# Batched product of attention weights and values over 96 heads

A Trainium2 kernel in Tile, and a series of changes to it. Each change is traced through the code, then its result is given.

The kernel multiplies 96 weight matrices of 1024 by 1024 by 1024 by 64 value matrices, taking the heads in 24 groups of four and each group in two units. GpSimd DMAs cast the weights to bf16 into the two `abf` buffers, and the tensor engine transposes them as fp32 words that hold two bf16 values each; the vector and scalar engines copy these out of PSUM into `at`. The tensor engine then lays the values out through `spread`, accumulates the products in `po`, and transposes `ot` back into `px`, from where the scalar engine, with the vector engine's help for the last unit, fills the ten-slot `osb` ring that DMAs store. The first values are loaded as fp32 by `nc.sync` into `v32`, which is slots 8 and 9 of `osb`, and the vector engine casts them into `vr`. Each engine has its own instruction stream inside one `tile_critical` block, and explicit semaphores supply all of the ordering between them.

## The reference

~~~python
import numpy as np
def setup_inputs():
    batch, n_heads, seq, head_dim = 8, 12, 1024, 64
    return {
        "attn_weights": np.random.randn(batch, n_heads, seq, seq).astype(np.float32),
        "v": np.random.randn(batch, n_heads, seq, head_dim).astype(np.float32),
    }
def reference(attn_weights: np.ndarray, v: np.ndarray) -> np.ndarray:
    return np.einsum('bhqs,bhsd->bhqd', attn_weights, v).astype(np.float32)
import numpy as _np_drawn
_drawn = setup_inputs
def setup_inputs():
    _np_drawn.random.seed(5946337)
    return _drawn()
~~~

## The kernel

This version passes the check below.

~~~python
from contextlib import ExitStack
import concourse.bass as bass
import concourse.tile as tile
from concourse import bass_utils, mybir
from concourse.bass import ds, ts
from concourse._compat import with_exitstack
@with_exitstack
def kernel_body(
    ctx: ExitStack,
    tc: tile.TileContext,
    attn_weights: bass.AP,
    v: bass.AP,
    out: bass.AP,
):
    nc = tc.nc
    fp32 = mybir.dt.float32
    bf16 = mybir.dt.bfloat16
    PE, DVE, ACT = (getattr(mybir.EngineType, x) for x in ("PE", "DVE", "Activation"))
    B, H, Q, S = attn_weights.shape
    D = v.shape[-1]
    NH = B * H
    P = 128
    VH = 4
    VP = P // VH
    G = Q // VP // 2
    GH = G // 2
    HP = P // 2
    KW = S // (2 * P)
    SB = S // P
    VB = S // VP // SB
    NV = NH // VH
    NU = 2 * NV
    BURST = 8
    HELD_FROM = NV - 8
    BY_SYNC = NV - 4
    RING = 5
    NO = 2 * RING
    HALVED = (0, NU - 2, NU - 1)
    def slot(q):
        return q % NO
    attn_q = attn_weights.rearrange("b (hq four) (p r) s -> (b hq) (four p) (r s)", four=VH, p=VP)
    out_q = out.rearrange("b (hq four) (p r) d -> (b hq) (four p) (r d)", four=VH, p=VP)
    out_2 = out.rearrange("b h q d -> (b h) q d").rearrange(
        "(hq two four) (p r) d -> hq (four p) two (r d)", two=2, four=VH, p=VP
    )
    v_2 = v.rearrange("b h q d -> (b h) q d").rearrange(
        "(hq two four) (p r) d -> hq (four p) two (r d)", two=2, four=VH, p=VP
    )
    def on_dve(g):
        return g % 8 in (0, 2, 4, 5, 7)
    def count_of(g):
        return sum(on_dve(x) == on_dve(g) for x in range(g + 1))
    PER_DVE = sum(on_dve(g) for g in range(G))
    PER_ACT = G - PER_DVE
    with tc.tile_critical(no_gpsimd_drain=True):
        sem = tc.alloc_semaphore
        sb = lambda name, shape, dt: nc.alloc_sbuf_tensor(name, shape, dt).ap()
        ident = sb("ident", [P, P], fp32)
        spread = sb("spread", [P, VB, P], bf16)
        abf = [sb(f"abf{i}", [P, G, S], bf16) for i in range(2)]
        at = sb("at", [P, G, KW, P, 2], bf16)
        vr = sb("vr", [P, 2, VB, SB * D], bf16)
        vbf = sb("vbf", [P, SB, VH, D], bf16)
        ot = sb("ot", [P, GH, P], fp32)
        osb = sb("osb", [P, NO, 2 * G, D], fp32)
        v32 = osb[:, ds(NO - 2, 2)].rearrange("p n r d -> p (n r d)")
        bank = [nc.alloc_psum_tensor(f"bank{i}", [P, 512], fp32).ap() for i in range(8)]
        pt = [b.rearrange("p (k j) -> p k j", k=KW) for b in bank[:4]]
        po = bank[4:6]
        px = bank[6:8]
        s_abf = [sem(f"s_abf{i}") for i in range(2)]
        s_second = {n: sem(f"s_second{n}") for n in HALVED}
        s_v0, s_v = sem("s_v0"), sem("s_v")
        s_osb, s_held, s_end = sem("s_osb"), sem("s_held"), sem("s_end")
        s_t = {True: sem("s_t_dve"), False: sem("s_t_act")}
        s_sp = [sem("s_sp_dve"), sem("s_sp_act")]
        s_m = [sem("s_m_dve"), sem("s_m_act")]
        s_back = sem("s_back")
        s_cp = [sem(f"s_cp{g}") for g in range(G - 4)]
        s_last = [sem("s_last_dve"), sem("s_last_act")]
        s_ot = [sem(f"s_ot{h}") for h in range(2)]
        s_vbf = [sem(f"s_vbf{h}") for h in range(2)]
        s_out, s_fin = sem("s_out"), [sem("s_fin0"), sem("s_fin1")]
        s_memset, s_const, s_vr = sem("s_memset"), sem("s_const"), sem("s_vr")
        s_half, s_free = sem("s_half"), sem("s_free")
        pe = nc.tensor
        def transpose_g(a, g, n):
            if g >= 4:
                pe.wait_ge(s_cp[g - 4], n)
            words = a[:, g].bitcast(fp32).rearrange("p (c k) -> p k c", k=KW)
            for k in range(KW):
                last = pe.matmul(
                    out=pt[g % 4][:, k],
                    lhsT=words[:, k],
                    rhs=ident,
                    is_transpose=True,
                    start=(k == 0),
                    stop=(k == KW - 1),
                )
            last.then_inc(s_t[on_dve(g)])
        def spread_v(two, banks):
            for h, ps in enumerate(banks):
                rows = ds(h * VP, VP)
                for b in range(VB):
                    last = pe.matmul(
                        out=ps,
                        lhsT=spread[rows, b],
                        rhs=vr[rows, two, b],
                        start=(b == 0),
                        stop=(b == VB - 1),
                    )
                last.then_inc(s_sp[h % 2])
        def transpose_back(parts=((0, 4, px[0]), (4, 4, px[1]))):
            for j0, jn, ps in parts:
                for j in range(jn):
                    last = pe.matmul(
                        out=ps[:, ds(j * P, P)],
                        lhsT=ot[:, j0 + j],
                        rhs=ident,
                        is_transpose=True,
                        start=(j == 0),
                        stop=(j == jn - 1),
                    )
                last.then_inc(s_back)
        def multiply(outs, h, half):
            n = 0
            for kw in range(KW):
                for par in range(2):
                    last = pe.matmul(
                        out=outs,
                        lhsT=vbf[:, 2 * kw + par, h],
                        rhs=at[:, ds(half * GH, GH), kw, ds(h * VP, VP), par],
                        start=(n == 0),
                        stop=(n == SB - 1),
                    )
                    n += 1
            return last
        def wait_both(s, n):
            for x in s:
                pe.wait_ge(x, n)
        def pe_unit(i, n, loaded, it):
            pe.wait_ge(*loaded)
            for g in range(G):
                if g == GH:
                    pe.wait_ge(s_half, n)
                transpose_g(abf[i], g, n)
            wait_both(s_ot, n)
            if i == 0:
                pe.wait_ge(s_vr, it)
                odd = pe.snap((it - 1) % 2)
                with pe.If(odd > 0):
                    spread_v(1, po + px)
                with pe.Else():
                    spread_v(0, po + px)
                wait_both(s_vbf, it * 2)
            transpose_back()
            wait_both(s_last, n)
            for hp in range(2):
                for h in range(2):
                    for half in range(2):
                        outs = po[hp][ds(half * D, D), ds(h * GH * VP, GH * VP)]
                        last = multiply(outs, 2 * hp + h, half)
                last.then_inc(s_m[hp])
        pe.wait_ge(s_const, 1 + VH)
        with nc.Fori(1, NV + 1, 1, engines=(PE,)) as it:
            loaded = pe.snap(it * 16)
            second = pe.snap(it * 2)
            first = pe.snap(second - 1)
            pe_unit(0, first, (s_abf[0], loaded), it)
            pe_unit(1, second, (s_abf[1], loaded), it)
        wait_both(s_ot, NU + 1)
        transpose_back()
        def engine(dve):
            eng = nc.vector if dve else nc.scalar
            copy = nc.vector.tensor_copy if dve else nc.scalar.copy
            per = PER_DVE if dve else PER_ACT
            e = 0 if dve else 1
            def spread_copy(h, ps, count):
                eng.wait_ge(s_sp[e], count)
                copy(
                    out=vbf[:, :, h], in_=ps.rearrange("p (k d) -> p k d", k=SB)
                ).then_inc(s_vbf[e])
            def back_copy(rows, j0, jn, ps, count):
                eng.wait_ge(s_back, count)
                return copy(
                    out=rows.rearrange("p (half j) d -> p j half d", half=2)[:, ds(j0, jn)],
                    in_=ps[:, ds(0, jn * P)].rearrange("p (j half d) -> p j half d", half=2, d=D),
                )
            def back_copies(rows, count, free=None):
                if free is not None:
                    eng.wait_ge(s_free, free)
                for k in range(2):
                    last = back_copy(rows, 4 * k, 4, px[k], count + k + 1)
                last.then_inc(s_out)
            def copy_g(g, count):
                eng.wait_ge(s_t[dve], count)
                ins = copy(
                    out=at[:, g].rearrange("c k j two -> c (k j two)"),
                    in_=bank[g % 4].bitcast(bf16),
                )
                if g < G - 4:
                    ins.then_inc(s_cp[g])
                elif g == (G - 1 if dve else G - 2):
                    ins.then_inc(s_last[e])
            def product(count):
                eng.wait_ge(s_m[e], count)
                copy(
                    out=ot.rearrange("c j (h p) -> c h j p", h=VH)[:, ds(2 * e, 2)],
                    in_=po[e].rearrange("c (h j p) -> c h j p", h=2, j=GH),
                ).then_inc(s_ot[e])
            mine = [g for g in range(G) if on_dve(g) == dve]
            def unit(n, base, rows, free):
                of_t, of_sp, of_back, of_m = base
                for g in mine:
                    copy_g(g, of_t + (n * per + count_of(g)))
                if n % 2 == 0:
                    spread_copy(e, po[e], of_sp + (n + 1))
                    spread_copy(2 + e, px[e], of_sp + (n + 2))
                if not dve:
                    back_copies(rows, of_back + 2 * n, free)
                product(of_m + (n + 1))
            un = 2 if dve else 4
            with nc.Fori(1, 2 * NV // un + 1, 1, engines=(DVE if dve else ACT,)) as it:
                base = [eng.snap(it * (un * k) - un * k) for k in (per, 1, 2, 1)]
                if not dve:
                    free = eng.snap(it + 0)
                    this = eng.snap((it - 1) % RING * 2)
                    last = eng.snap((it + (RING - 2)) % RING * 2)
                for n in range(un):
                    rows = None
                    if not dve:
                        at_slot = last + 1 if n == 0 else this + (n - 1) // 2
                        rows = osb[:, ds(at_slot, 1), ds((n - 1) % 2 * G, G)].rearrange(
                            "p one r d -> p (one r) d"
                        )
                    unit(n, base, rows, free if n == 1 and not dve else None)
            k = 1 - e
            rows = osb[:, slot(NV - 1), ds(G, G)]
            back_copy(rows, 4 * k, 4, px[k], 2 * NU + k + 1).then_inc(s_fin[k])
        nc.vector.memset(ident, 0.0).then_inc(s_memset)
        nc.vector.memset(spread, 0.0).then_inc(s_memset)
        for h in range(2):
            nc.vector.memset(ot[:, :, ds(h * HP, HP)], 0.0).then_inc(s_ot[h])
        nc.vector.wait_ge(s_v0, 16 * 4)
        nc.vector.tensor_copy(out=vr.rearrange("p two b x -> p (two b x)"), in_=v32).then_inc(s_vr, 2)
        engine(True)
        engine(False)
        pool = nc.gpsimd
        def load_attn(n):
            pieces = [(0, GH), (GH, GH)] if n in HALVED else [(0, G)]
            for g0, gn in pieces:
                pool.dma_start(
                    out=abf[n % 2][:, ds(g0, gn)].rearrange("p g s -> p (g s)"),
                    in_=attn_q[n // 2][:, ds((n % 2 * G + g0) * S, gn * S)],
                ).then_inc(s_abf[n % 2] if g0 == 0 else s_second[n], 16)
        def load_v(iv):
            pool.dma_start(
                out=vr.rearrange("p two b x -> p two (b x)"), in_=v_2[iv]
            ).then_inc(s_v, 16)
        def store(q, fours, eng, done):
            eng.wait_ge(s_out, 2 * (q + fours) + 1)
            at_slot = osb[:, ds(slot(q), fours)].rearrange("p n r d -> p n (r d)")
            eng.dma_start(
                out=out_2[q // 2] if fours == 2 else out_q[q],
                in_=at_slot if fours == 2 else at_slot[:, 0],
                **({"single_packet": True} if eng is pool else {}),
            ).then_inc(done, 16)
        load_attn(0)
        load_attn(1)
        pool.wait_ge(s_memset, 2)
        pool.affine_select(
            out=ident,
            in_=ident,
            compare_op=mybir.AluOpType.not_equal,
            fill=1.0,
            base=0,
            pattern=[[-1, P]],
            channel_multiplier=1,
        ).then_inc(s_const)
        for h in range(VH):
            pool.wait_ge(s_const, h + 1)
            pool.affine_select(
                out=spread[ds(h * VP, VP)],
                in_=spread[ds(h * VP, VP)],
                compare_op=mybir.AluOpType.not_equal,
                fill=1.0,
                base=0,
                pattern=[[1, VB], [-1, P]],
                channel_multiplier=VB,
            ).then_inc(s_const)
        for n in range(NU - 2):
            q, i = n // 2, n % 2
            if i == 0 and q % 2 == 1 and q + 1 < NV:
                for s in s_sp:
                    pool.wait_ge(s, 2 * q + 2)
                load_v((q + 1) // 2)
            pool.wait_ge(s_t[True], (n + 1) * PER_DVE)
            load_attn(n + 2)
            if i == 0 and q % BURST == 0 and 0 < q <= HELD_FROM:
                for k in range(q - BURST, q, 2):
                    store(k, 2, pool, s_osb)
            if i == 1 and q % BURST == 1 and 1 < q:
                pool.wait_ge(s_osb, 16 * (q // 2))
                pool.sem_inc(s_free, BURST // 2)
        for q in range(HELD_FROM, BY_SYNC, 2):
            store(q, 2, pool, s_held)
        pool.drain()
        v32_2 = v32.rearrange("p (two x) -> p two x", two=2)
        for two, p0, pn in ((0, 0, P), (1, 0, 96), (1, 96, 22), (1, 118, 10)):
            nc.sync.dma_start(
                out=v32_2[ds(p0, pn), two], in_=v_2[0][ds(p0, pn), two]
            ).then_inc(s_v0, 16)
        nc.sync.sem_inc(s_free, RING)
        def relay(to, of, n, by=1):
            nc.sync.wait_ge(of, n)
            nc.sync.sem_inc(to, by)
        relay(s_half, s_second[0], 16)
        relay(s_half, s_abf[1], 16)
        with nc.Fori(1, NV // 2, 1, engines=(mybir.EngineType.SP,)) as it:
            four, eight = (nc.sync.snap(it * x) for x in (32, 16))
            for n in range(4):
                relay(s_half, s_abf[n % 2], four + 16 * (n // 2))
                if n == 2:
                    relay(s_vr, s_v, eight, 2)
        for n in HALVED[1:]:
            relay(s_half, s_second[n], 16)
        store(NV - 4, 2, nc.sync, s_end)
        store(NV - 2, 1, nc.sync, s_end)
        rows = osb[:, slot(NV - 1)].rearrange("p (u half j) d -> p u half j d", u=2, half=2)
        outs = out_q[NV - 1].rearrange("p (u half j d) -> p u half j d", u=2, half=2, j=GH)
        nc.sync.wait_ge(s_out, NU)
        nc.sync.dma_start(out=outs[:, 0], in_=rows[:, 0]).then_inc(s_end, 16)
        for k in range(2):
            nc.sync.wait_ge(s_fin[k], 1)
            js = ds(4 * k, 4)
            nc.sync.dma_start(out=outs[:, 1, :, js], in_=rows[:, 1, :, js]).then_inc(s_end, 16)
        nc.sync.wait_ge(s_osb, 16 * (HELD_FROM // 2))
        nc.sync.wait_ge(s_held, 16 * (BY_SYNC - HELD_FROM) // 2)
        nc.sync.wait_ge(s_end, 16 * 5)
_INS = ['attn_weights', 'v']
_OUTS = [((8, 12, 1024, 64), 'float32')]
def kernel(**inputs):
    import numpy as _np
    import concourse.bacc as _bacc
    import concourse.tile as _tile
    from concourse import mybir as _mybir
    from concourse.bass_utils import run_bass_kernel_spmd as _run
    nc = _bacc.Bacc("TRN2", target_bir_lowering=False, num_devices=1)
    arrays, args = {}, []
    for name in _INS:
        a = _np.ascontiguousarray(inputs[name])
        if a.dtype.kind in "iu":
            a = a.astype(_np.int64)
        arrays[f"in_{name}_dram"] = a
        args.append(nc.dram_tensor(f"in_{name}_dram", a.shape, _mybir.dt.from_np(a.dtype), kind="ExternalInput").ap())
    for i, (shape, dtype) in enumerate(_OUTS):
        dt = _mybir.dt.from_np(_np.dtype(dtype))
        args.append(nc.dram_tensor(f"out_{i}_dram", shape, dt, kind="ExternalOutput").ap())
    with _tile.TileContext(nc) as tc:
        kernel_body(tc, *args)
    r = _run(nc, [arrays], core_ids=[0])
    got = tuple(r.results[0][f"out_{i}_dram"] for i in range(len(_OUTS)))
    return got[0]
~~~

## The check

Each version is built for the chip and then run in the instruction-level simulator with its race detector on. The run must end, and the outputs must be finite and agree with the reference within bounds. A version can fail by a data race (a PSUM bank conflict among them), a semaphore race, a deadlock, NaN or inf, wrong values, a read of memory that it has not written, or a refusal by the build. The simulator fills memory that was never written with NaN and refuses most reads of bytes that still belong to an earlier tile. Tile gives a tile its slot at its first write; tiles of one tag take their slots in the order in which the code first writes them, while other ready work may be reordered; a deadlock over slots is found when the kernel is built.

## Change 1, to the kernel above

~~~diff
--- before.py
+++ after.py
@@ -70,7 +70,7 @@
         px = bank[6:8]
         s_abf = [sem(f"s_abf{i}") for i in range(2)]
         s_second = {n: sem(f"s_second{n}") for n in HALVED}
-        s_v0, s_v = sem("s_v0"), sem("s_v")
+        s_v0_ahead, s_v0, s_v = sem("s_v0_ahead"), sem("s_v0"), sem("s_v")
         s_osb, s_held, s_end = sem("s_osb"), sem("s_held"), sem("s_end")
         s_t = {True: sem("s_t_dve"), False: sem("s_t_act")}
         s_sp = [sem("s_sp_dve"), sem("s_sp_act")]
@@ -241,7 +241,7 @@
         nc.vector.memset(spread, 0.0).then_inc(s_memset)
         for h in range(2):
             nc.vector.memset(ot[:, :, ds(h * HP, HP)], 0.0).then_inc(s_ot[h])
-        nc.vector.wait_ge(s_v0, 16 * 4)
+        nc.vector.wait_ge(s_v0, 16 * 5)
         nc.vector.tensor_copy(out=vr.rearrange("p two b x -> p (two b x)"), in_=v32).then_inc(s_vr, 2)
         engine(True)
         engine(False)
@@ -265,6 +265,7 @@
                 in_=at_slot if fours == 2 else at_slot[:, 0],
                 **({"single_packet": True} if eng is pool else {}),
             ).then_inc(done, 16)
+        pool.wait_ge(s_v0, 16)
         load_attn(0)
         load_attn(1)
         pool.wait_ge(s_memset, 2)
@@ -306,7 +307,7 @@
             store(q, 2, pool, s_held)
         pool.drain()
         v32_2 = v32.rearrange("p (two x) -> p two x", two=2)
-        for two, p0, pn in ((0, 0, P), (1, 0, 96), (1, 96, 22), (1, 118, 10)):
+        for two, p0, pn in ((0, 0, HP), (0, HP, HP), (1, 0, 96), (1, 96, 22), (1, 118, 10)):
             nc.sync.dma_start(
                 out=v32_2[ds(p0, pn), two], in_=v_2[0][ds(p0, pn), two]
             ).then_inc(s_v0, 16)
~~~

The change splits the first load of `v32` into two 64-partition DMAs, raises the vector engine's `s_v0` wait to five DMAs, and makes `pool` wait for `s_v0` at 16 before `load_attn(0)`. Two things are to be checked: whether `s_v0` at 16 identifies one definite completed DMA when `pool` tests it, and whether the five DMAs together fill `v32` before the `tensor_copy` into `vr`.

All five `nc.sync.dma_start` calls of the split loop still end in `.then_inc(s_v0, 16)`; the new `s_v0_ahead` is allocated and used nowhere. `nc.sync` issues the five with no wait between them, so they are in flight together and the count climbs from 0 to 80. `pool.wait_ge(s_v0, 16)` asks for a fifth of that total. The Trainium skill's page "DMA: Bandwidth & Descriptors" states that a DMA's 16 arrives in parts, that DMAs in flight on one semaphore can fill a count for each other, and that a later one may finish first. The first DMA, the last one or a mixture can meet the wait, which is a semaphore race.

The pieces cover block 0 at partitions 0–63 and 64–127, and block 1 at 0–95, 96–117 and 118–127. `16 * 5` is the whole total of 80, so the `tensor_copy` follows all of them.

`load_attn(0)` writes only `abf[0]`, so no data on a chip would be harmed; the check still rejects the ambiguous wait.

Verdict: it fails with a semaphore race.

Result: the version failed with a semaphore race.

~~~text
SemaphoreRace: Pool (I-702) waits for semaphore $106 s_v0 >= 16, which can be met by SP (I-877) (incremented it to 16) and also by SP (I-881) (incremented it to 80): on hardware the wait may pass after either.
~~~

## Change 2, to the kernel above

~~~diff
--- before.py
+++ after.py
@@ -70,7 +70,7 @@
         px = bank[6:8]
         s_abf = [sem(f"s_abf{i}") for i in range(2)]
         s_second = {n: sem(f"s_second{n}") for n in HALVED}
-        s_v0, s_v = sem("s_v0"), sem("s_v")
+        s_v0_ahead, s_v0, s_v = sem("s_v0_ahead"), sem("s_v0"), sem("s_v")
         s_osb, s_held, s_end = sem("s_osb"), sem("s_held"), sem("s_end")
         s_t = {True: sem("s_t_dve"), False: sem("s_t_act")}
         s_sp = [sem("s_sp_dve"), sem("s_sp_act")]
@@ -241,6 +241,7 @@
         nc.vector.memset(spread, 0.0).then_inc(s_memset)
         for h in range(2):
             nc.vector.memset(ot[:, :, ds(h * HP, HP)], 0.0).then_inc(s_ot[h])
+        nc.vector.wait_ge(s_v0_ahead, 16)
         nc.vector.wait_ge(s_v0, 16 * 4)
         nc.vector.tensor_copy(out=vr.rearrange("p two b x -> p (two b x)"), in_=v32).then_inc(s_vr, 2)
         engine(True)
@@ -265,6 +266,7 @@
                 in_=at_slot if fours == 2 else at_slot[:, 0],
                 **({"single_packet": True} if eng is pool else {}),
             ).then_inc(done, 16)
+        pool.wait_ge(s_v0_ahead, 16)
         load_attn(0)
         load_attn(1)
         pool.wait_ge(s_memset, 2)
@@ -306,10 +308,10 @@
             store(q, 2, pool, s_held)
         pool.drain()
         v32_2 = v32.rearrange("p (two x) -> p two x", two=2)
-        for two, p0, pn in ((0, 0, P), (1, 0, 96), (1, 96, 22), (1, 118, 10)):
+        for two, p0, pn in ((0, 0, HP), (1, 96, 22), (1, 118, 10), (0, HP, HP), (1, 0, 96)):
             nc.sync.dma_start(
                 out=v32_2[ds(p0, pn), two], in_=v_2[0][ds(p0, pn), two]
-            ).then_inc(s_v0, 16)
+            ).then_inc(s_v0 if two or p0 else s_v0_ahead, 16)
         nc.sync.sem_inc(s_free, RING)
         def relay(to, of, n, by=1):
             nc.sync.wait_ge(of, n)
~~~

The change splits the first `v32` load in two, reorders the five DMAs, and signals the leading one through `s_v0_ahead`, on which `pool` and the vector engine now wait. Two things are to be checked: whether the two vector waits together cover every byte of `v32` that the `tensor_copy` reads, and whether the `s_v0_ahead` DMA can complete without anything that `pool` issues after its wait.

`s_v0 if two or p0 else s_v0_ahead` picks `s_v0_ahead` only for `(0, 0, HP)`, where both values are 0. The other four raise `s_v0` to 4 × 16 = 64. Each vector wait therefore asks for the full total of its semaphore, 16 and `16 * 4`, and no smaller set of that semaphore's DMAs can meet it. Block 0 is filled at partitions 0–63 and 64–127, block 1 at 96–117, 118–127 and 0–95. That is every byte of `v32`, with no overlap, so the order among the pieces does not matter, and the `tensor_copy` stands behind both waits.

The five DMAs are the first instructions that `nc.sync` issues, and no wait precedes them on that engine. They read `v_2[0]` and write `osb` slots 8 and 9, which nothing has used yet. The first wait of `nc.sync` on a load by `pool` is `relay(s_half, s_second[0], 16)`, after all five. Thus `s_v0_ahead` reaches 16 with `pool` still held, and `load_attn(0)` then proceeds.

Verdict: it passes the check.

Result: the version passed the check.

## Change 3, on top of change 2

This one passes the check and is taken as given; later changes start from it.

~~~diff
--- before.py
+++ after.py
@@ -308,7 +308,7 @@
             store(q, 2, pool, s_held)
         pool.drain()
         v32_2 = v32.rearrange("p (two x) -> p two x", two=2)
-        for two, p0, pn in ((0, 0, HP), (1, 96, 22), (1, 118, 10), (0, HP, HP), (1, 0, 96)):
+        for two, p0, pn in ((0, 0, HP), (0, HP, HP), (1, 0, 96), (1, 96, 22), (1, 118, 10)):
             nc.sync.dma_start(
                 out=v32_2[ds(p0, pn), two], in_=v_2[0][ds(p0, pn), two]
             ).then_inc(s_v0 if two or p0 else s_v0_ahead, 16)
~~~

## Change 4, on top of change 3

~~~diff
--- before.py
+++ after.py
@@ -241,7 +241,6 @@
         nc.vector.memset(spread, 0.0).then_inc(s_memset)
         for h in range(2):
             nc.vector.memset(ot[:, :, ds(h * HP, HP)], 0.0).then_inc(s_ot[h])
-        nc.vector.wait_ge(s_v0_ahead, 16)
         nc.vector.wait_ge(s_v0, 16 * 4)
         nc.vector.tensor_copy(out=vr.rearrange("p two b x -> p (two b x)"), in_=v32).then_inc(s_vr, 2)
         engine(True)
~~~

The change removes the vector engine's wait on `s_v0_ahead`, leaving only its `s_v0` wait of `16 * 4` before `v32` is copied into `vr`. Two things are to be checked: whether the `tensor_copy` is still ordered after the DMA that increments `s_v0_ahead`, and whether later writes to the `osb` slots under `v32` are ordered after that same DMA.

`(0, 0, HP)` alone raises `s_v0_ahead`, and `nc.sync` issues it first. The four DMAs behind it raise `s_v0` to exactly 64, so the remaining wait needs every increment of all four. The Trainium skill's page "DMA: Bandwidth & Descriptors" gives a rule by which a 64-partition DMA from this queue divides over all 16 DMA engines, and states that each engine consumes its ring in order, and that its semaphore write lands only after every earlier write of that engine. `(0, HP, HP)` posts one increment per engine, each behind that engine's share of `(0, 0, HP)`. At 64 the first piece has therefore landed too, and the `tensor_copy` reads it complete.

`v32` is `osb` slots 8 and 9. The scalar engine's first write there is in `back_copies` at `it` = 1, `n` = 0, into slot 9, behind `s_back`. The tensor engine raises `s_back` after `pe.wait_ge(s_vr, it)`, hence after the copy, and after `pe.wait_ge(s_const, 1 + VH)`. `pool` raises `s_const` only past `pool.wait_ge(s_v0_ahead, 16)`, so these writes follow the DMA.

Verdict: it passes the check.

Result: the version passed the check.
